# A change to a kernel

A Trainium2 kernel in raw Bass. Each change is traced through the code before it is run; then its result is given, and at the end why.

## The inputs

From the reference program:

~~~python
D_MODEL = 2048
BATCH = 1
SEQ = 256
DEPTH = 2
HEAD_DIM = 128
N_HEADS_A = D_MODEL // HEAD_DIM
N_KV_A = 4
ROT_DIM = HEAD_DIM // 4
IDX_HEADS = 16
IDX_DIM = 64
IDX_ROT = IDX_DIM // 4
TOPK_MAX = 256
N_HEADS_B = D_MODEL // HEAD_DIM
N_KV_B = 4
BLOCK_Q = 128
PLE_DIM = 256
ROPE_THETA = 500000.0
LN_EPS = 1e-5
N_A_LAYERS = DEPTH // 2
N_B_LAYERS = DEPTH - N_A_LAYERS
ALPHA = (2.0 * DEPTH) ** 0.25
BETA = (8.0 * DEPTH) ** -0.25
WIDTH_A = N_HEADS_A * HEAD_DIM
KVW_A = N_KV_A * HEAD_DIM
SPLITS_A = tuple(int(c) for c in np.cumsum([WIDTH_A, KVW_A, KVW_A, WIDTH_A, IDX_HEADS * IDX_DIM, IDX_DIM]))
COLS_A = WIDTH_A + 2 * KVW_A + WIDTH_A + IDX_HEADS * IDX_DIM + IDX_DIM + IDX_HEADS
WIDTH_B = N_HEADS_B * HEAD_DIM
KVW_B = N_KV_B * HEAD_DIM
DEPTH_2 = 1
MIX_WIDTH = D_MODEL
MLA_WIDTH = D_MODEL // 2
HGRN_WIDTH = MIX_WIDTH - MLA_WIDTH
MLA_HEADS = 8
MLA_V_DIM = MLA_WIDTH // MLA_HEADS
MLA_NOPE_DIM = 128
MLA_ROPE_DIM = 64
MLA_Q_RANK = D_MODEL // 4
N_MOD = 6
def setup_inputs(seed=0):
    out = dict(first_inputs(seed))
    for name, value in second_inputs(seed + 1).items():
        if name != "x":
            out[name + "_2"] = value
    return out
def setup_inputs(seed=0):
    import zlib
    import numpy as np
    out = dict(_drawn_inputs(seed))
    spreads = {}
    factors = {'b_mod_2': 3.718,
     'post_mix_g_2': 4.153,
     'pre_mlp_g_2': 4.052,
     'post_mlp_g_2': 4.531,
     'q_norm_g_2': 8.0,
     'kv_norm_g_2': 8.0,
     'hgrn_norm_g_2': 18.612,
     'hgrn_lb_logits_fwd_2': 4.75,
     'hgrn_lb_logits_bwd_2': 4.359}
    for name, (base, spread) in spreads.items():
        noise = np.random.default_rng([zlib.crc32(name.encode()), seed]).standard_normal(out[name].shape)
        drawn = base * np.exp(spread * noise) if base else spread * noise
        out[name] = __import__('jax').numpy.asarray(drawn.astype(out[name].dtype))
    for name, factor in factors.items():
        out[name] = (out[name] * factor).astype(out[name].dtype)
    return out
~~~

## The kernel

This version passes the check below. Parts that the changes do not touch are left out, as marked.

~~~python
from collections import defaultdict, namedtuple
from contextlib import ExitStack
import concourse.bass as bass
from concourse import mybir
F32 = mybir.dt.float32
F32R = mybir.dt.float32r
I32 = mybir.dt.int32
U8 = mybir.dt.uint8
ACT = mybir.ActivationFunctionType
ALU = mybir.AluOpType
AXX = mybir.AxisListType.X
P = 128
RB = 2
T = RB * P
D = 2048
# ... lines 16 to 19 left out
GROUP = NH // NKV
# ... lines 21 to 25 left out
LN_EPS, RMS_EPS = 1e-5, 1e-6
# ... lines 27 to 66 left out
    for n, (name, units, mods, kq, width) in enumerate(STAGES):
# ... lines 68 to 81 left out
PLAN = plan()
def raw_plan():
    at, slots, counts, before = 0, [], [], []
    last, n = [-1] * 4, [0] * 4
    for st in PLAN.values():
        places = range(3 if st.name in THREE_RAW else 4)
        for _ in range(4 * st.units + sum(st.mods)):
# ... lines 89 to 95 left out
    return slots, counts, before, sorted((last[k], k) for k in range(4))
RAW_SLOT, RAW_COUNT, RAW_BEFORE, RAW_LAST = raw_plan()
def quarter_at(st, u, j):
    return st.q0[u] + j + LEAD[st.mods[u]][j]
def slot(st, u, j):
    return (st.r0[u] + j) % RING
# ... lines 102 to 106 left out
class Lane:
# ... lines 108 to 110 left out
    def at(self, key="step"):
        return self.base.get(key, 0) + self.n[key]
    def did(self, ins):
        ins.then_inc(self.step, 1)
        self.n["step"] += 1
    def sync(self):
        self.eng.wait_ge(self.step, self.at())
    def link(self, ins):
        self.did(ins)
        self.sync()
    def loop(self, count, per, body, first=0):
# ... lines 122 to 152 left out
def crossed(x, half, flip=False):
    (plane, _), d = x.ap[1], 0
# ... lines 155 to 157 left out
def build(nc, d, out):
    ctx = ExitStack()
    with ctx:
# ... lines 161 to 163 left out
        def _(eng):
            sync_program(nc, eng, m, d, out)
        @block.gpsimd
        def _(eng):
            pool_program(nc, eng, m, d)
        @block.scalar
        def _(eng):
            scalar_program(nc, eng, m, d)
        @block.vector
        def _(eng):
            vector_program(nc, eng, m, d)
        @block.tensor
        def _(eng):
            tensor_program(nc, eng, m, d)
def memory(nc, ctx, d, out):
# ... lines 179 to 183 left out
    def sem(name):
        return ctx.enter_context(nc.semaphore(name))
    arena = nc.alloc_sbuf_tensor("arena", [P, WORDS], F32)
    base = nc.lookup_mloc(arena).addr
    def at(name, word, shape, dt=F32):
# ... lines 189 to 203 left out
    m.hi, m.lo = sb("w_high", [P, RING, 2048], F32R), sb("w_low", [P, RING, 2048], F32R)
    m.xh, m.xl = sb("x_high", [P, KT, T], F32R), sb("x_low", [P, KT, T], F32R)
    m.const = sb("const", [P, NCONST])
    m.ident, m.ones = m.const[:, C_IDENT:C_IDENT + P], m.const[:, C_ONES:C_ONES + P]
# ... lines 208 to 214 left out
    m.st = sb("stats", [P, RB, 4, 6])
    m.mv = sb("mean_var", [P, 2 * RB, 2])
    m.rstd = sb("rstd", [P, 2 * RB])
    m.msq = sb("mean_square", [P, 2 * RB])
    m.x_sq = sb("x_square_sums", [P, RB, 4])
    m.dummy = sb("credit_word", [P, 1])
    m.res = at("residual", 0, [P, RB, D])
# ... lines 222 to 299 left out
    m.mix = at("mix", 4096, [P, RB, D])
    m.x_ga = at("x_row_gate", 8192, [P, D])
    m.x_pg = at("x_row_post", 10240, [P, D])
    m.x_g1 = at("x_row_gain", 12288, [P, D])
    m.x_sc = at("x_row_scale", 14336, [P, D])
    m.x_sh = at("x_row_shift", 16384, [P, D])
# ... lines 306 to 318 left out
    m.s_raw_used = sem("raw_used")
    m.s_w_high = sem("w_high")
    m.s_w_used = sem("w_used")
    m.s_x_high_ready = sem("x_high_ready")
    m.s_x_low_ready = sem("x_low_ready")
    m.s_y_ready = sem("y_ready")
# ... lines 325 to 341 left out
    m.s_mod_stored = sem("mod_stored")
    m.s_pool_step = sem("pool_step")
    m.s_act_step = sem("act_step")
    m.s_dve_step = sem("dve_step")
# ... lines 346 to 351 stand in the diff
    m.s_ple_free = sem("ple_free")
    m.s_x4_ready = sem("x4_ready")
    m.s_mlp_done = sem("mlp_done")
    m.s_res2_landed = sem("res2_landed")
# ... lines 356 to 436 left out
    m.s_x_sq = sem("x_squares")
    m.s_x_added = sem("x_added")
# ... lines 439 to 448 left out
    m.s_h_oc = sem("h_oc")
    m.s_h_ms1 = sem("h_ms1")
    m.s_h_std = sem("h_std")
    m.s_g_free = [sem(f"product_free_{b}") for b in range(2)]
# ... lines 453 to 458 stand in the diff
        turn(i)
    tail(n - 1)
def rows(ap, n):
# ... lines 462 to 468 left out
def sync_program(nc, sp, m, d, out):
    lane = Lane(sp, m.s_pe_step)
    def load_quarter(st, u, j, src):
        at = quarter_at(st, u, j)
        if RAW_BEFORE[at] >= 0:
            sp.wait_ge(m.s_raw_used, RAW_BEFORE[at] + 5)
        k = RAW_SLOT[at]
        sp.dma_start(m.raw[:, k, 0:st.kq * st.width], src).then_inc(m.s_landed[k], 16)
    def load_tile(at, src):
        sp.wait_ge(m.s_raw_used, RAW_BEFORE[at] + 5)
        k = RAW_SLOT[at]
        sp.dma_start(m.raw[:, k, :], src).then_inc(m.s_landed[k], 16)
    def load_unit(name, u, after=()):
        st = PLAN[name]
# ... lines 483 to 489 left out
    def gemm(name, before_tail=None, next_too=True, after=()):
        st = PLAN[name]
        def turn(i):
            load_unit(name, 2 * i + 1, after)
            load_unit(name, 2 * i + 2, after)
# ... lines 495 to 577 left out
    mlp = PLAN["mlp"]
# ... lines 579 to 590 left out
    lane = Lane(pool, m.s_pool_step)
# ... lines 592 to 612 left out
    for rb in range(RB):
# ... lines 614 to 622 left out
def scalar_program(nc, act, m, d):
    lane = Lane(act, m.s_act_step)
    def high(st, u, js=range(4), aside=None):
# ... lines 626 to 633 left out
    def high_unit(name, u, js=range(4), aside=None):
        high(PLAN[name], u, js, aside)
# ... lines 636 to 643 left out
    def gemm(name, take, next_too=True, late=0, aside=None):
        st = PLAN[name]
        def by(u):
            return aside and (lambda j: aside(4 * u + j + 4 - RING))
        def turn(i):
            high_unit(name, 2 * i + 1, aside=by(2 * i))
            take(st, i, 0)
            high_unit(name, 2 * i + 2, aside=by(2 * i + 1))
            take(st, i, 1)
# ... lines 653 to 664 left out
    def keep(tile, col, func=ACT.Copy):
        def take(st, i, k):
            src = product(st, i, k)
            act.activation(tile[:, :, bass.ds(col + st.width * (2 * i + k), st.width)], src, func).then_inc(m.s_g_free[k], 1)
# ... lines 669 to 671 left out
    def high_columns(k0, uses):
        for q in range(uses):
            n = lane.n["T"]
            act.wait_ge(m.s_t_full[n % 2], n // 2 + 1)
# ... lines 676 to 684 stand in the diff
        high_unit("a_idx", 0, [c])
    mod_bias(0, MODS_FIRST)
    act.wait_ge(m.s_cond_landed, 16)
    act.activation(m.cond[:], m.cond[:], ACT.Silu).then_inc(m.s_cond_ready, 1)
# ... lines 689 to 693 left out
    def index_aside(b):
        if b == KEYS_AT:
            act.wait_ge(m.s_a_ktp, 1)
            act.activation(m.a_ikt[:], m.u[:, 1, 0:T], ACT.Copy).then_inc(m.s_a_k_copied, 1)
# ... lines 698 to 703 left out
        if 0 <= t < IDX_PAIRS:
            act.wait_ge(m.s_a_iqt, t + 1)
            act.activation(m.a_iqt[:, t % 2], m.t[:, 0, 0:T], ACT.Copy).then_inc(m.s_a_iqc, 1)
# ... lines 707 to 713 left out
    def a_scores_aside(b):
# ... lines 715 to 725 left out
        if 0 <= t < PAIRS:
            act.wait_ge(m.s_a_qtp, t + 1)
            act.activation(m.a_qt[:, t % 2], m.t[:, 0, :], ACT.Copy).then_inc(m.s_a_qtc, 1)
# ... lines 729 to 734 left out
    def group_high(c, transposed, done):
        act.wait_ge(transposed, c + 1)
        act.activation(m.xh[:, GROUP * c:GROUP * c + GROUP, :].rearrange("p (a k) t -> p a (k t)", a=2), m.pairs[c % 2][:], ACT.Copy).then_inc(done, 1)
    def probs_copied(c):
        for n in range(3):
# ... lines 740 to 743 left out
            act.activation(m.a_pt[c % 2][:, n], m.g[:, i % 4, :], ACT.Copy).then_inc(m.s_a_ptc, 1)
# ... lines 745 to 748 left out
    probs_copied(3)
    group_high(1, m.s_a_ogt, m.s_a_xh)
    group_high(2, m.s_a_ogt, m.s_a_xh)
    group_high(3, m.s_a_ogt, m.s_a_xh)
# ... lines 753 to 759 stand in the diff
            act.activation(m.ple_s[:, k], src, ACT.Sigmoid).then_inc(m.s_g_free[k], 1)
        gemm(name_ple, gate, late=2)
    def arriving(name):
        high_columns(0, 4)
        high_unit(name, 0, [3])
        high_columns(8, 4)
# ... lines 766 to 774 left out
    def scores_aside(b):
        if b == B_KEYS_AT:
            act.wait_ge(m.s_b_k_t, 1)
            act.activation(m.b_kt[:].rearrange("p (a k) t -> p a (k t)", a=2), m.t[:], ACT.Copy).then_inc(m.s_b_k_copied, 1)
        t = b - B_DOTS_AT
        if 0 <= t < PAIRS:
            act.wait_ge(m.s_b_z, t + 1)
            for hh, bank in enumerate((m.t[:, 1], m.u[:, 1])):
# ... lines 783 to 785 left out
                act.activation(m.b_z11[:, h:h + HD], bank[:, T:384], ACT.Copy, scale=HD ** -0.5).then_inc(m.s_b_zc, 1)
# ... lines 787 to 817 left out
    group_high(1, m.s_b_ogt, m.s_b_xh)
    weights(3)
    group_high(2, m.s_b_ogt, m.s_b_xh)
    group_high(3, m.s_b_ogt, m.s_b_xh)
# ... lines 822 to 828 stand in the diff
        keep(m.pf, 0, ACT.Sigmoid)(st, i, k)
        if (i, k) == (1, 0):
            act.wait_ge(m.s_h_lb, 2)
            act.activation(m.h_l0[:, :, 0], m.h_l0[:, :, 0], ACT.Sigmoid).then_inc(m.s_h_lbs, 1)
    gemm("c_f", forget, late=1)
    high_unit("c_hq", 0, [3])
# ... lines 835 to 847 left out
    def log_f_high(h):
# ... lines 849 to 853 left out
        act.activation(m.h_lfh[:], lf, ACT.Copy).then_inc(m.s_h_lfh, 1)
# ... lines 855 to 861 left out
    def heads_slot(n):
# ... lines 863 to 882 left out
        if p >= 0 and s == 5:
# ... lines 884 to 886 left out
            for rb in range(RB):
                squares = m.h_kt[:, 1, P * rb:P * rb + P] if p == HH - 1 else m.pf[:, rb, HD * p:HD * p + HD]
                act.activation(squares, bank[:, P * rb:P * rb + P], ACT.Square, accum_out=m.h_ms[:, rb, p:p + 1]).then_inc(m.s_h_sq, 1)
    def by_rows(name, first, tile, func, col, slots, ahead):
        st, done = PLAN[name], first
        for u in range(st.units):
            for j in range(4):
                for rb in range(RB):
                    if j == 3:
                        if rb == 0:
                            act.wait_ge(m.s_r_done, done + u + 1)
                        else:
                            act.wait_ge(m.s_w_used, 4 * (st.g0 + u) + 8)
                        act.activation(tile[:, rb, col + st.width * u:col + st.width * (u + 1)], m.g[:, rb, 0:st.width], func).then_inc(m.s_r_free[rb], 1)
                    slots(8 * (done + u) + 2 * j + rb)
                ahead(u, j)
    def ahead_of(name):
        st = PLAN[name]
        def ahead(u, j):
            if j == 0:
                high_unit(name, u, [3])
            elif u + 1 < st.units:
                high_unit(name, u + 1, [j - 1])
            else:
                high_unit(st.next, 0, [j - 1])
        return ahead
    log_f_high(0)
    by_rows("c_hi", 0, m.pv, ACT.Copy, 0, heads_slot, ahead_of("c_hi"))
# ... lines 915 to 921 stand in the diff
        act.wait_ge(m.s_m_pmt, q + 1)
        act.activation(m.xh[:, 2 * q:2 * q + 2, :], bank.rearrange("p (k t) -> p k t", k=2), ACT.Copy).then_inc(m.s_m_pmh, 1)
    uq, ukv = PLAN["uq"], PLAN["ukv"]
    def h_std(heads, n):
        act.wait_ge(m.s_h_ms1, n)
        act.activation(m.h_r[:, :, heads], m.h_ms[:, :, heads], ACT.Sqrt).then_inc(m.s_h_std, 1)
# ... lines 928 to 930 left out
    for j in range(4):
        act.wait_ge(m.s_w_used, 4 * uq.g0 + 4 + j + 1)
        act.activation(m.mq[:, :, 2 * j:2 * j + 2, 0:NOPE + ROPE],
                       m.g[:, 2 * (j % 2):2 * (j % 2) + 2, 0:384].rearrange("p r (h e) -> p r h e", h=2), ACT.Copy).then_inc(m.s_g_free[j % 2], 1)
# ... lines 935 to 942 left out
    for j in range(4):
        act.wait_ge(m.s_w_used, 4 * ukv.g0 + 4 + j + 1)
        act.activation(m.mkv[:, :, 512 * j:512 * j + 512], m.g[:, 2 * (j % 2):2 * (j % 2) + 2, :], ACT.Copy).then_inc(m.s_g_free[j % 2], 1)
# ... lines 946 to 950 left out
    def mla_slot(n):
# ... lines 952 to 967 left out
        if 0 <= h < MH and odd:
# ... lines 969 to 971 left out
            for rb in range(RB):
                act.activation(m.m_lg[:, rb], m.t[:, 1, T * rb:T * rb + T], ACT.Exp, scale=mscale, bias=m.m_nm[:, h % 2, rb:rb + 1],
                               accum_out=m.m_sum[:, h % 2, rb:rb + 1]).then_inc(m.s_m_p, 1)
    oh, om = PLAN["c_oh"], PLAN["c_om"]
    for b in range(8):
        u, j = divmod(b, 4)
        for rb in range(RB):
            mla_slot(2 * b + rb)
        if b % 2:
            k = (b // 2) % 2
            act.wait_ge(m.s_w_used, 4 * (oh.g0 + u) + 4 + j + 1)
            act.activation(m.mix[:, :, 512 * (b // 2):512 * (b // 2) + 512], m.g[:, 2 * k:2 * k + 2, :], ACT.Copy).then_inc(m.s_g_free[k], 1)
        st, v = (oh, b + 3) if b + 3 < 8 else (om, b - 5)
# ... lines 985 to 990 left out
    high(om, 1, [0])
    mla_slot(20)
    high(om, 1, [1, 2, 3])
    act.wait_ge(m.s_cond_landed, 32)
# ... lines 995 to 1009 stand in the diff
    def squares(q, k):
        act.wait_ge(m.s_w_used, 4 * (mlp.g0 + 8 * q + k) + 8)
        lane.did(act.activation(m.ur[:, k % 2], m.g[:, 2 * (k % 2):2 * (k % 2) + 2, :], ACT.Relu))
        act.wait_ge(m.s_act_step, lane.at())
        act.activation(m.ur[:, k % 2], m.ur[:, k % 2], ACT.Square).then_inc(m.s_g_free[k % 2], 1)
    def u_high(q, k):
        for half in range(2):
            b = (mlp_t0 + half) % 2
            act.wait_ge(m.s_t_full[b], (mlp_t0 + half) // 2 + 4 * q + k + 1)
            act.activation(m.uh[:, 4 * k + 2 * half:4 * k + 2 * half + 2, :], m.t[:, b, :].rearrange("p (k t) -> p k t", k=2), ACT.Copy)\
               .then_inc(m.s_x_high_ready, 1)
    mlp_t0 = lane.n["T"]
    def quarter(q, last):
        for k in range(8):
# ... lines 1024 to 1031 left out
            if last and k == 4:
                mod_store(3, MODS_MIXER, MODS_LAST)
            if 1 <= k <= 3:
                u_high(q, k - 1)
            if k < 7 or not last:
# ... lines 1037 to 1043 stand in the diff
    def low(st, u, js=range(4), aside=None):
        n = st.kq * st.width
        for j in js:
            at = quarter_at(st, u, j)
            dve.wait_ge(m.s_w_high, 4 * (st.g0 + u) + j + 1)
            r = slot(st, u, j)
            dve.tensor_tensor(m.lo[:, r, 0:n], m.raw[:, RAW_SLOT[at], 0:n], m.hi[:, r, 0:n].bitcast(F32), ALU.subtract).then_inc(m.s_raw_used, 1)
# ... lines 1051 to 1055 left out
    def low_unit(name, u, js=range(4), aside=None):
        low(PLAN[name], u, js, aside)
    def mod_tile(tile, at):
        dve.wait_ge(m.s_landed[RAW_SLOT[at]], 16 * RAW_COUNT[at])
        w = m.raw[:, RAW_SLOT[at], :]
        stt(w, w, 1.0, m.cond[:], ALU.mult, ALU.mult, accum_out=m.modc[:, tile:tile + 1]).then_inc(m.s_raw_used, 1)
    def mod_rows(part, first, last):
# ... lines 1063 to 1066 left out
        dve.tensor_tensor(m.modr[0:n, :], m.u[0:n, 0, 0:P], m.brow[0:n, :], ALU.add).then_inc(m.s_mod_row, 1)
    def product_done(st, i, k):
        dve.wait_ge(m.s_w_used, 4 * (st.g0 + 2 * i + k) + 8)
    def gemm(name, take=None, next_too=True, late=0, aside=None):
        st = PLAN[name]
# ... lines 1072 to 1076 left out
        def turn(i):
            low_unit(name, 2 * i + 1, aside=by(2 * i))
            after(i, 0)
            low_unit(name, 2 * i + 2, aside=by(2 * i + 1))
            after(i, 1)
# ... lines 1082 to 1090 left out
    def low_columns(k0, uses):
        for q in range(uses):
            n = lane.n["T"]
            dve.wait_ge(m.s_x_high_ready, lane.n["xh"] + 1)
            k = slice(k0 + 2 * q, k0 + 2 * q + 2)
            dve.tensor_tensor(m.xl[:, k, :], m.t[:, n % 2, :].rearrange("p (k t) -> p k t", k=2), m.xh[:, k, :].bitcast(F32), ALU.subtract)\
               .then_inc(m.s_t_free[n % 2], 1)
            lane.n["T"] += 1
            lane.n["xh"] += 1
    def products_kept(name):
        st = PLAN[name]
        used = st.s0 + PRODUCTS.get(name, st.units)
        for b in range(2):
            dve.wait_ge(m.s_g_free[b], used // 2 + 1)
    def rope(x, heads, half, rates, rb, tmp, out=None):
        out = x if out is None else out
        view = [m.cs[:, c, rb, rates:rates + half].unsqueeze(1).unsqueeze(1).broadcast_to((P, heads, 2, half)) for c in range(2)]
        halves = x.rearrange("p h (a e) -> p h a e", a=2)
        by = [tmp[:, c, 0:heads * 2 * half].rearrange("p (h a e) -> p h a e", h=heads, a=2) for c in range(2)]
        for c in range(2):
            lane.did(dve.tensor_tensor(by[c], halves, view[c], ALU.mult))
# ... lines 1112 to 1120 stand in the diff
        lane.sync()
    def mean_square():
# ... lines 1123 to 1128 stand in the diff
        for c in range(4):
            normalise(c)
            if c in (0, 3):
                low_unit(following, 0, [3 if c else 2])
            low_columns(4 * c, 2)
    for c in range(4):
        k = slice(4 * c, 4 * c + 4)
        dve.wait_ge(m.s_x_high_ready, c + 1)
        dve.tensor_tensor(m.xl[:, k, :], m.x0t[:, k, :], m.xh[:, k, :].bitcast(F32), ALU.subtract).then_inc(m.s_x_low_ready, 1)
# ... lines 1138 to 1142 left out
    for rb in range(RB):
# ... lines 1144 to 1152 left out
    dve.tensor_scalar(m.turns[:], m.turns[:], -1.0, 1.5707963267948966, ALU.mult, ALU.add).then_inc(m.s_angles_ready, 1)
# ... lines 1154 to 1157 left out
    for rb in range(RB):
# ... lines 1159 to 1192 left out
    for rb in range(RB):
# ... lines 1194 to 1199 left out
        for lg, first, last in ((lg0, 0, P), (lg1, P, 384)):
# ... lines 1201 to 1209 left out
    def head_low(bank, h):
        xl, xh = (x[:, bass.ds(h, 1), :].rearrange("p k t -> p (k t)") for x in (m.xl, m.xh))
        return dve.tensor_tensor(xl, m.t[:, bank, T:2 * T], xh.bitcast(F32), ALU.subtract)
    def group_low(c, high_ready, done):
        dve.wait_ge(high_ready, c + 1)
        xl, xh = (x[:, GROUP * c:GROUP * c + GROUP, :].rearrange("p (a k) t -> p a (k t)", a=2) for x in (m.xl, m.xh))
# ... lines 1216 to 1237 left out
    def norm_and_embed(name_out, name_ple, layer):
        def add(st, i, k):
# ... lines 1240 to 1243 left out
            stt(m.res[:, :, chunk(u)], m.res[:, :, chunk(u)], ALPHA, m.g[:, 2 * k:2 * k + 2, :], ALU.mult, ALU.add).then_inc(m.s_g_free[k], 1)
            dve.wait_ge(m.s_g_free[k], s + 2)
            for rb in range(RB):
                lane.did(dve.bn_stats(m.st[:, rb, u, :], m.res[:, rb, chunk(u)]))
        gemm(name_out, add, late=2)
        lane.sync()
# ... lines 1250 to 1256 stand in the diff
                lane.did(stt(x[rb], x[rb], m.mv[:, rb, 0:1], m.row_g[:, chunk(c)], ALU.subtract, ALU.mult))
            lane.sync()
            for rb in range(RB):
                stt(x[rb], x[rb], m.rstd[:, rb:rb + 1], m.row_b[:, chunk(c)], ALU.mult, ALU.add).then_inc(m.s_y_ready, 1)
                lane.n["y"] += 1
        arriving(layer_normed, name_ple)
        dve.wait_ge(m.s_y_ready, lane.n["y"])
        def embed(st, i, k):
# ... lines 1265 to 1272 left out
            dve.wait_ge(m.s_g_free[k], s + 2)
            dve.wait_ge(m.s_ple_full, 4 * layer + u + 1)
            dve.tensor_tensor(m.ple_s[:, k], m.ple_s[:, k], m.u[:], ALU.mult).then_inc(m.s_ple_free, 1)
            dve.wait_ge(m.s_ple_free, 4 * layer + u + 2)
            ins = dve.tensor_tensor(x, x, m.ple_s[:, k], ALU.add)
            if layer == 0:
                ins.then_inc(m.s_y_ready, 1)
# ... lines 1280 to 1349 left out
    def normed(x, gain, shift, out, following):
        def scaled(c):
            for rb in range(RB):
                lane.did(stt(out[:, rb, chunk(c)], x[:, rb, chunk(c)], m.rstd[:, rb:rb + 1], gain[:, chunk(c)], ALU.mult, ALU.mult))
            lane.sync()
            o = out[:, :, chunk(c)]
            dve.tensor_tensor(o, o, shift[:, chunk(c)].unsqueeze(1).broadcast_to((P, RB, 512)), ALU.add).then_inc(m.s_y_ready, 1)
            lane.n["y"] += 1
        arriving(scaled, following)
# ... lines 1359 to 1365 stand in the diff
        dve.wait_ge(m.s_h_lbs, 1)
        f = m.pf[:, :, 512 * u:512 * u + 512]
        bound = m.h_l0[:, u // 2, 0, 512 * (u % 2):512 * (u % 2) + 512].unsqueeze(1).broadcast_to((P, RB, 512))
        lane.link(dve.tensor_scalar(m.h_t[:], f, -1.0, 1.0, ALU.mult, ALU.add))
        lane.link(dve.tensor_tensor(m.h_t[:], m.h_t[:], bound, ALU.mult))
        dve.tensor_tensor(f, f, m.h_t[:], ALU.add).then_inc(m.s_h_fr, 1)
    def forget(st, i, k):
        if (i, k) == (0, 1):
            dve.wait_ge(m.s_h_rows, 64)
            for dr in range(2):
                bound = m.h_l0[:, dr, 0]
                dve.tensor_tensor(bound, bound, m.h_l0[:, dr, 1], ALU.subtract).then_inc(m.s_h_lb, 1)
# ... lines 1378 to 1400 left out
    def decayed(h, group):
        dve.wait_ge(m.s_h_ex, 4 * h + 2 * group + 2)
        for l in range(4):
            half = P >> (4 * group + l)
# ... lines 1405 to 1444 left out
    def mla_norm(n):
        if n == MLA_STD_SLOT - 1:
# ... lines 1447 to 1452 left out
            for s, n0 in parts:
                for rb in range(RB):
                    lane.did(dve.bn_aggr(m.mv[:, n0 + rb, :], m.st[:, rb, n0 // RB:n0 // RB + 1, :]))
            lane.sync()
# ... lines 1457 to 1463 stand in the diff
                    if n0 + rb < 2 * RB - 1:
                        lane.did(ins)
            ins.then_inc(m.s_m_norm, 1)
        if n == MLA_STD_SLOT + 4:
            lane.link(dve.memset(m.m_krd[:], 0.0))
# ... lines 1469 to 1484 left out
    for q, bank in enumerate((m.u[:, 0], m.u[:, 1], m.g[:, 3])):
        dve.wait_ge(m.s_m_pmh, q + 1)
        k = slice(2 * q, 2 * q + 2)
        dve.tensor_tensor(m.xl[:, k, :], bank.rearrange("p (k t) -> p k t", k=2), m.xh[:, k, :].bitcast(F32), ALU.subtract).then_inc(m.s_m_pml, 1)
# ... lines 1489 to 1525 left out
    for rb in range(RB):
# ... lines 1527 to 1533 left out
    def mla_slot(n):
# ... lines 1535 to 1549 left out
        if 0 <= h - 2 < MH and not odd:
            c = h - 2
            dve.wait_ge(m.s_m_xh, c + 1)
            dve.tensor_tensor(m.xl[:, c, :], m.u[:, 1, T:2 * T], m.xh[:, c, :].bitcast(F32), ALU.subtract).then_inc(m.s_m_done, 1)
    oh, om = PLAN["c_oh"], PLAN["c_om"]
# ... lines 1555 to 1561 left out
    def add_mix(b):
        k = b % 2
        dve.wait_ge(m.s_w_used, 4 * om.g0 + 4 + b + 1)
        x = m.mix[:, :, chunk(b % 4)]
        dve.tensor_tensor(x, x, m.g[:, 2 * k:2 * k + 2, :], ALU.add).then_inc(m.s_g_free[k], 1)
        dve.wait_ge(m.s_g_free[k], (om.s0 + b) // 2 + 2)
# ... lines 1568 to 1573 stand in the diff
    for k in range(2):
        dve.wait_ge(m.s_g_free[k], om.s0 // 2 + 1)
    add_mix(0)
    low(om, 0, [3])
# ... lines 1578 to 1584 left out
    add_mix(3)
    low(om, 1, [2])
    add_mix(4)
    low(om, 1, [3])
    add_mix(5)
# ... lines 1590 to 1623 stand in the diff
    def hidden_low(q, k):
        for half in range(2):
            b = (t0 + half) % 2
            dve.wait_ge(m.s_x_high_ready, x0 + 8 * q + 2 * k + half + 1)
            s = slice(4 * k + 2 * half, 4 * k + 2 * half + 2)
            dve.tensor_tensor(m.ul[:, s, :], m.t[:, b, :].rearrange("p (k t) -> p k t", k=2), m.uh[:, s, :].bitcast(F32), ALU.subtract)\
               .then_inc(m.s_t_free[b], 1)
    def hidden_quarter(q, last):
        for k in range(8):
# ... lines 1633 to 1644 left out
            if k >= 4:
# ... lines 1646 to 1650 left out
                dve.wait_ge(m.s_w_used, 4 * (mlp.g0 + 8 * q + k) + 8)
# ... lines 1652 to 1654 left out
                ins.then_inc(m.s_g_free[k % 2], 1)
                if last:
                    dve.wait_ge(m.s_g_free[k % 2], mlp.s0 // 2 + 4 * q + k // 2 + 2)
                    for rb in range(RB):
                        lane.did(dve.bn_stats(m.st[:, rb, k - 4, :], m.y[:, rb, chunk(k - 4)]))
    def gain_chunk(c):
        y = m.y[:, :, chunk(c)]
        lane.did(dve.tensor_tensor(y, y, m.z_pg[:, chunk(c)].unsqueeze(1).broadcast_to((P, RB, 512)), ALU.mult))
    for q in range(4):
        hidden_quarter(q, q == 3)
    lane.sync()
# ... lines 1666 to 1672 stand in the diff
            stt(x, m.y[:, rb, chunk(c)], m.rstd[:, rb:rb + 1], x, ALU.mult, ALU.add).then_inc(m.s_mlp_done, 1)
def tensor_program(nc, pe, m, d):
    lane = Lane(pe, m.s_pe_step)
    def quarter(st, u, j, pair, x0, first, last, xh=m.xh, xl=m.xl, middle=None):
        pe.wait_ge(m.s_raw_used, quarter_at(st, u, j) + 5)
        for kk in range(st.kq):
            if middle and kk == st.kq // 2:
                middle()
            for rb in range(RB):
                a, w = slice(P * rb, P * rb + P), (slot(st, u, j), slice(st.width * kk, st.width * kk + st.width))
                bank = m.g[:, 2 * pair + rb, 0:st.width]
                parts = ((xh, m.hi), (xh, m.lo), (xl, m.hi))
                for n, (x, wt) in enumerate(parts):
# ... lines 1686 to 1691 stand in the diff
            quarter(st, u, j, pair, 4 * j, j == 0, j == 3, xh, xl)
            if aside:
                aside(j)
    def gemm(name, after=None, first=None, aside=None):
        st = PLAN[name]
        def pair(i, first=None):
# ... lines 1698 to 1706 left out
    def mod_turn(first, last):
        n = last - first
        pe.transpose(m.u[0:n, 0, 0:P], m.modc[:, first:last], m.ident).then_inc(m.s_mod_turned, 1)
    def bank_for_columns():
        n = lane.n["T"]
        pe.wait_ge(m.s_t_free[n % 2], n // 2 + 1)
        lane.n["T"] += 1
        return n % 2
    def blocks(b, src):
        for kt in range(2):
            for rb in range(RB):
                ins = pe.transpose(m.t[:, b, T * kt + P * rb:T * kt + P * rb + P], src(kt, rb), m.ident)
        ins.then_inc(m.s_t_full[b], 1)
    def columns(x, uses, y_total=0, per_chunk=0):
        base = lane.n["y"]
        for q in range(uses):
            if per_chunk:
                pe.wait_ge(m.s_y_ready, base + per_chunk * (q // 2 + 1))
# ... lines 1725 to 1727 left out
    def arriving(x, y_total, per_chunk):
        def go(st):
            n, y = lane.n["T"], lane.n["y"]
            pe.wait_ge(m.s_g_free[0], st.s0 // 2 + 1)
            def arrive(c):
                if per_chunk:
                    pe.wait_ge(m.s_y_ready, y + per_chunk * (c + 1))
                for q in (2 * c, 2 * c + 1):
                    blocks(bank_for_columns(), lambda kt, rb: x[:, rb, T * q + P * kt:T * q + P * kt + P])
            arrive(0)
            for c in range(4):
                for b in range(2):
                    pe.wait_ge(m.s_t_free[b], (n + 2 * c + 2 + 1 - b) // 2 + 1)
# ... lines 1741 to 1746 stand in the diff
            pe.wait_ge(m.s_t_free[b], (n + 1 - b) // 2 + 1)
    def pieces(dst, src, n, sem):
        for a in range(n):
            ins = pe.transpose(dst(a), src(a), m.ident)
        ins.then_inc(sem, 1)
    def first_columns(st):
        pe.wait_ge(m.s_g_free[0], st.s0 // 2 + 1)
# ... lines 1754 to 1816 left out
        for n, (lg, first) in enumerate(((lg0, 0), (lg1, 0), (lg1, P))):
# ... lines 1818 to 1854 left out
    def groups_arriving(done, last_columns):
        def go(st):
            for j in range(4):
                pe.wait_ge(done, j + 1)
                quarter(st, 0, j, 0, 4 * j, j == 0, j == 3)
                if j == 0:
                    last_columns()
# ... lines 1862 to 1908 left out
    def later_sums(c):
        pe.wait_ge(m.s_b_spr, 2 * c + 2)
        first, second = m.b_sp[c], m.b_sp2[c]
# ... lines 1912 to 1971 left out
    def heads_slot(n):
# ... lines 1973 to 2019 left out
        if p >= 0 and s == 5:
# ... lines 2021 to 2024 left out
            pe.wait_ge(m.s_r_free[RB - 1], 1 + p // 4)
            for blk in range(RB):
                for k in range(RB):
# ... lines 2028 to 2040 stand in the diff
            for j in range(4):
                pe.wait_ge(m.s_raw_used, quarter_at(st, u, j) + 5)
                for rb in range(RB):
                    if j == 0 and first + u:
                        pe.wait_ge(m.s_r_free[rb], first + u)
                    ins = half(st, u, j, m.g[:, rb], rb, 4 * j, j == 0, j == 3)
                    if rb:
                        ins.then_inc(m.s_w_used, 1)
# ... lines 2049 to 2056 left out
    for q, bank in enumerate((m.u[:, 0], m.u[:, 1], m.g[:, 3])):
        for kt in range(2):
# ... lines 2059 to 2062 left out
    for rb in range(RB):
# ... lines 2064 to 2072 left out
    for st, x0 in ((uq, 0), (ukv, 4)):
# ... lines 2074 to 2132 left out
    oh, om = PLAN["c_oh"], PLAN["c_om"]
    for b in range(8):
        u, j = divmod(b, 4)
        k = (b // 2) % 2
        if b % 2 == 0:
            pe.wait_ge(m.s_g_free[k], (oh.s0 + b // 2) // 2 + 1)
        pe.wait_ge(m.s_raw_used, quarter_at(oh, u, j) + 5)
        for rb in range(RB):
            ins = half(oh, u, j, m.g[:, 2 * k + rb], rb, 8 + 4 * (b % 2), b % 2 == 0, b % 2 == 1)
            if rb:
# ... lines 2143 to 2149 stand in the diff
        if j == 0:
            pe.wait_ge(m.s_m_done, 4 + 4 * u + 2)
        pe.wait_ge(m.s_raw_used, quarter_at(om, u, j) + 5)
        for rb in range(RB):
            ins = half(om, u, j, m.g[:, 2 * k + rb], rb, 4 * u, True, True)
            if rb:
# ... lines 2156 to 2163 stand in the diff
        for half in range(2):
            b = (t0 + half) % 2
            pe.wait_ge(m.s_t_free[b], (t0 + half) // 2 + 4 * q + k + 1)
            blocks(b, lambda kt, rb: m.ur[:, k % 2, rb, T * half + P * kt:T * half + P * kt + P])
    def hidden_quarter(q, first=None, last=False):
        for k in range(8):
# ... lines 2170 to 2172 left out
            elif k == 4:
                pe.wait_ge(m.s_g_free[0], mlp.s0 // 2 + 4 * q + 3)
                for j in range(4):
                    if j == 2:
                        hidden_columns(q, 3)
                    for half in range(2):
                        pe.wait_ge(m.s_t_free[(t0 + half) % 2], (t0 + half) // 2 + 4 * q + j + 2)
# ... lines 2180 to 2188 left out
def shape_constants():
# ... lines 2190 to 2201 left out
    def level(l):
        half = P >> l
# ... lines 2204 to 2290 left out
~~~

## The check

Each version is built for the chip and then run in the instruction-level simulator with its race detector on. The run must end, and the outputs must be finite and agree with the reference within bounds. A version can fail by a data race, a semaphore race, a deadlock, NaN or inf, wrong values, a read of memory that it has not written, or a refusal by the build. The simulator fills memory that was never written with NaN and refuses most reads of bytes that still belong to an earlier tile.

## Change 1, to the kernel above

~~~diff
--- before.py
+++ after.py
@@ -346,6 +346,9 @@
     m.s_pe_step = sem("pe_step")
     m.s_angles_ready = sem("angles_ready")
     m.s_sin_ready = sem("sin_ready")
+    m.s_first_rows = sem("first_rows_whole")
+    m.s_first_gate = sem("first_rows_gate")
+    m.s_om_rows = sem("mix_rows_whole")
     m.s_var_ready = sem("var_ready")
     m.s_std_ready = sem("std_ready")
     m.s_ple_full = sem("ple_full")
@@ -453,6 +456,8 @@
     m.s_t_full = [sem(f"transposed_full_{b}") for b in range(2)]
     m.s_t_free = [sem(f"transposed_free_{b}") for b in range(2)]
     return m
+ROWS_TWO = ((0, 0), (0, 1), (1, 0), (1, 1), (0, 2), (1, 2), (0, 3), (1, 3))
+ROWS_THREE = ((0, 0), (0, 1), (0, 2), (1, 0), (1, 1), (1, 2), (0, 3), (1, 3))
 def gemm_turns(st, turn, tail):
     n = st.units // 2
     for i in range(n - 1):
@@ -676,9 +681,18 @@
             act.activation(m.xh[:, k0 + 2 * q:k0 + 2 * q + 2, :], m.t[:, n % 2, :].rearrange("p (k t) -> p k t", k=2), ACT.Copy)\
                .then_inc(m.s_x_high_ready, 1)
             lane.n["T"] += 1
-    def std(n, columns=RB):
-        act.wait_ge(m.s_var_ready, n)
-        act.activation(m.rstd[:, 0:columns], m.msq[:, 0:columns], ACT.Sqrt).then_inc(m.s_std_ready, 1)
+    def std(first=0, last=RB):
+        lane.n["var"] += 1
+        act.wait_ge(m.s_var_ready, lane.n["var"])
+        act.activation(m.rstd[:, first:last], m.msq[:, first:last], ACT.Sqrt).then_inc(m.s_std_ready, 1)
+    def row_high(items, some):
+        for i in some:
+            rb, c = items[i]
+            n = lane.n["T"]
+            act.wait_ge(m.s_t_full[n % 2], n // 2 + 1)
+            act.activation(m.xh[:, 4 * c:4 * c + 4, P * rb:P * rb + P], m.t[:, n % 2, :].rearrange("p (k t) -> p k t", k=4), ACT.Copy)\
+               .then_inc(m.s_x_high_ready, 1)
+            lane.n["T"] += 1
     for c in range(4):
         act.wait_ge(m.s_xt_landed[c], 16)
         act.activation(m.xh[:, 4 * c:4 * c + 4, :], m.x0t[:, 4 * c:4 * c + 4, :], ACT.Copy).then_inc(m.s_x_high_ready, 1)
@@ -753,7 +767,7 @@
     high_unit("a_out", 0, [3])
     def norm_and_embed(name_out, name_ple, layer):
         gemm(name_out, nothing, late=1)
-        std(layer + 1)
+        std()
         arriving(name_ple)
         def gate(st, i, k):
             src = product(st, i, k)
@@ -822,7 +836,7 @@
     high_unit("b_out", 0, [3])
     norm_and_embed("b_out", "ple1", 1)
     high_unit("c_f", 0, [2])
-    std(3)
+    std()
     arriving("c_f")
     act.wait_ge(m.s_res_stored, 16)
     def forget(st, i, k):
@@ -915,7 +929,7 @@
     def with_norm(n):
         heads_slot(n)
         if n == MLA_STD_SLOT:
-            std(4, 2 * RB)
+            std(0, 2 * RB)
     by_rows("c_mla", 2, m.pm, ACT.Copy, 0, heads_slot, ahead_of("c_mla"))
     by_rows("c_hg", 4, m.pg, ACT.Silu, 0, with_norm, ahead_of("c_hg"))
     for q, bank in enumerate((m.u[:, 0], m.u[:, 1], m.g[:, 3])):
@@ -995,15 +1009,22 @@
     act.activation(m.cond[:], m.cond[:], ACT.Silu).then_inc(m.s_cond_ready, 1)
     act.wait_ge(m.s_gain_rows_landed, 64)
     act.activation(m.x_sc[:], m.x_sc[:], ACT.Identity, bias=1.0).then_inc(m.s_x_scale, 1)
-    high_unit("mlp", 0, [0, 1])
-    std(5)
+    high_unit("mlp", 0, [0])
+    def whole(rb):
+        std(rb, rb + 1)
+        for c in range(4):
+            act.wait_ge(m.s_x_added, 4 * rb + c + 1)
+            act.activation(m.mix[:, rb, 512 * c:512 * c + 512], m.res[:, rb, 512 * c:512 * c + 512], ACT.Square, accum_out=m.x_sq[:, rb, c:c + 1]).then_inc(m.s_x_sq, 1)
+        std(rb, rb + 1)
+    whole(0)
+    high_unit("mlp", 0, [1])
+    row_high(ROWS_THREE, [0, 1])
     high_unit("mlp", 0, [2])
-    for c in range(4):
-        for rb in range(RB):
-            act.wait_ge(m.s_x_added, 2 * c + rb + 1)
-            act.activation(m.mix[:, rb, 512 * c:512 * c + 512], m.res[:, rb, 512 * c:512 * c + 512], ACT.Square, accum_out=m.x_sq[:, rb, c:c + 1]).then_inc(m.s_x_sq, 1)
-    std(6)
-    arriving("mlp")
+    row_high(ROWS_THREE, [2])
+    whole(1)
+    row_high(ROWS_THREE, [3, 4])
+    high_unit("mlp", 0, [3])
+    row_high(ROWS_THREE, [5, 6, 7])
     mlp = PLAN["mlp"]
     def mlp_high(q, k, js=range(4)):
         high(mlp, 8 * q + k, js)
@@ -1037,7 +1058,7 @@
                 mlp_high(q, k + 1, [3])
     for q in range(4):
         quarter(q, q == 3)
-    std(7)
+    std()
 def vector_program(nc, dve, m, d):
     lane = Lane(dve, m.s_dve_step)
     stt = dve.scalar_tensor_tensor
@@ -1112,9 +1133,19 @@
         lane.sync()
         lane.did(dve.tensor_tensor(out[:, :, 0:half], by[0][:, :, 0, :], by[1][:, :, 1, :], ALU.subtract))
         lane.link(dve.tensor_tensor(out[:, :, half:2 * half], by[1][:, :, 0, :], by[0][:, :, 1, :], ALU.add))
-    def inverse_std(n, columns=RB):
-        dve.wait_ge(m.s_std_ready, n)
-        lane.link(dve.reciprocal(m.rstd[:, 0:columns], m.rstd[:, 0:columns]))
+    def inverse_std(first=0, last=RB):
+        lane.n["std"] += 1
+        dve.wait_ge(m.s_std_ready, lane.n["std"])
+        lane.link(dve.reciprocal(m.rstd[:, first:last], m.rstd[:, first:last]))
+    def row_low(items, i):
+        rb, c = items[i]
+        n = lane.n["T"]
+        dve.wait_ge(m.s_x_high_ready, lane.n["xh"] + 1)
+        k, t = slice(4 * c, 4 * c + 4), slice(P * rb, P * rb + P)
+        dve.tensor_tensor(m.xl[:, k, t], m.t[:, n % 2, :].rearrange("p (k t) -> p k t", k=4), m.xh[:, k, t].bitcast(F32), ALU.subtract)\
+           .then_inc(m.s_t_free[n % 2], 1)
+        lane.n["T"] += 1
+        lane.n["xh"] += 1
     def spread(n_chunks):
         for rb in range(RB):
             lane.did(dve.bn_aggr(m.mv[:, rb, :], m.st[:, rb, 0:n_chunks, :]))
@@ -1123,6 +1154,10 @@
         mean, var = m.mv[:, 0:RB, 0], m.mv[:, 0:RB, 1]
         lane.link(dve.tensor_tensor(m.msq[:, 0:RB], mean, mean, ALU.mult))
         stt(m.msq[:, 0:RB], m.msq[:, 0:RB], RMS_EPS, var, ALU.add, ALU.add).then_inc(m.s_var_ready, 1)
+    def row_mean_square(rb):
+        mean, var = m.mv[:, rb, 0:1], m.mv[:, rb, 1:2]
+        lane.link(dve.tensor_tensor(m.msq[:, rb:rb + 1], mean, mean, ALU.mult))
+        stt(m.msq[:, rb:rb + 1], m.msq[:, rb:rb + 1], RMS_EPS, var, ALU.add, ALU.add).then_inc(m.s_var_ready, 1)
     def chunk(c):
         return slice(512 * c, 512 * c + 512)
     def arriving(normalise, following):
@@ -1250,7 +1285,7 @@
         spread(4)
         dve.tensor_scalar(m.msq[:, 0:RB], m.mv[:, 0:RB, 1], LN_EPS, None, ALU.add).then_inc(m.s_var_ready, 1)
         dve.wait_ge(m.s_rows_landed, 32 * (layer + 1))
-        inverse_std(layer + 1)
+        inverse_std()
         def layer_normed(c):
             x = [m.res[:, rb, chunk(c)] for rb in range(RB)]
             for rb in range(RB):
@@ -1359,7 +1394,7 @@
     lane.sync()
     spread(4)
     mean_square()
-    inverse_std(3)
+    inverse_std()
     normed(m.res, m.c_g1, m.c_sh, m.c_h, "c_f")
     def forget_gates(u):
         dve.wait_ge(m.s_g_free[u % 2], PLAN["c_f"].s0 // 2 + u // 2 + 2)
@@ -1457,7 +1492,7 @@
             lane.link(dve.tensor_tensor(m.msq[:], m.mv[:, :, 0], m.mv[:, :, 0], ALU.mult))
             stt(m.msq[:], m.msq[:], RMS_EPS, m.mv[:, :, 1], ALU.add, ALU.add).then_inc(m.s_var_ready, 1)
         if n == MLA_STD_SLOT + 1:
-            inverse_std(4, 2 * RB)
+            inverse_std(0, 2 * RB)
             for s, n0 in parts:
                 for rb in range(RB):
                     ins = stt(m.pm[:, rb, s], m.pm[:, rb, s], m.rstd[:, n0 + rb:n0 + rb + 1], m.m_rg[:, s], ALU.mult, ALU.mult)
@@ -1568,6 +1603,17 @@
         if b >= 4:
             for rb in range(RB):
                 lane.did(dve.bn_stats(m.st[:, rb, b % 4, :], m.mix[:, rb, chunk(b % 4)]))
+    def add_row(b, rb):
+        k, c = b % 2, b % 4
+        x = m.mix[:, rb, chunk(c)]
+        if rb == 0:
+            dve.wait_ge(m.s_om_rows, b - 5)
+            lane.link(dve.tensor_tensor(x, x, m.g[:, 2 * k, :], ALU.add))
+        else:
+            dve.wait_ge(m.s_w_used, 4 * om.g0 + 4 + b + 1)
+            dve.tensor_tensor(x, x, m.g[:, 2 * k + 1, :], ALU.add).then_inc(m.s_g_free[k], 1)
+            dve.wait_ge(m.s_g_free[k], (om.s0 + b) // 2 + 2)
+        lane.did(dve.bn_stats(m.st[:, rb, c, :], x))
     mla_slot(16)
     low(om, 0, [2])
     mla_slot(17)
@@ -1590,34 +1636,64 @@
     def mix_gain(c):
         x = m.mix[:, :, chunk(c)]
         lane.did(dve.tensor_tensor(x, x, m.x_pg[:, chunk(c)].unsqueeze(1).broadcast_to((P, RB, 512)), ALU.mult))
+    def mix_gain_row(rb, c):
+        x = m.mix[:, rb, chunk(c)]
+        lane.did(dve.tensor_tensor(x, x, m.x_pg[:, chunk(c)], ALU.mult))
+    def whole(rb):
+        lane.sync()
+        lane.link(dve.bn_aggr(m.mv[:, rb, :], m.st[:, rb, 0:4, :]))
+        row_mean_square(rb)
+        for c in (2, 3):
+            mix_gain_row(rb, c)
+        inverse_std(rb, rb + 1)
+        for c in range(4):
+            x = m.res[:, rb, chunk(c)]
+            stt(x, m.mix[:, rb, chunk(c)], m.rstd[:, rb:rb + 1], x, ALU.mult, ALU.add).then_inc(m.s_x_added, 1)
+    def second(rb):
+        dve.wait_ge(m.s_x_sq, 4 * rb + 4)
+        lane.link(dve.tensor_reduce(m.msq[:, rb:rb + 1], m.x_sq[:, rb, :], AXX, ALU.add))
+        dve.tensor_scalar(m.msq[:, rb:rb + 1], m.msq[:, rb:rb + 1], 1.0 / D, RMS_EPS, ALU.mult, ALU.add).then_inc(m.s_var_ready, 1)
+        inverse_std(rb, rb + 1)
+    def mlp_normed(rb, c):
+        o = m.mix[:, rb, chunk(c)]
+        lane.link(stt(o, m.res[:, rb, chunk(c)], m.rstd[:, rb:rb + 1], m.x_g1[:, chunk(c)], ALU.mult, ALU.mult))
+        dve.tensor_tensor(o, o, m.x_sh[:, chunk(c)], ALU.add).then_inc(m.s_y_ready, 1)
+        lane.n["y"] += 1
     dve.wait_ge(m.s_x_gains, 1)
     lane.sync()
     mix_gain(0)
+    add_row(6, 0)
     mix_gain(1)
-    add_mix(6)
-    lane.sync()
-    mix_gain(2)
+    add_row(7, 0)
+    dve.wait_ge(m.s_res2_landed, 16)
+    whole(0)
     low_unit("mlp", 0, [0])
-    add_mix(7)
-    lane.sync()
-    spread(4)
-    mean_square()
-    mix_gain(3)
-    dve.wait_ge(m.s_res2_landed, 16)
-    inverse_std(5)
-    lane.sync()
-    for c in range(4):
-        for rb in range(RB):
-            x = m.res[:, rb, chunk(c)]
-            stt(x, m.mix[:, rb, chunk(c)], m.rstd[:, rb:rb + 1], x, ALU.mult, ALU.add).then_inc(m.s_x_added, 1)
-    low_unit("mlp", 0, [1])
-    dve.wait_ge(m.s_x_sq, 2 * 4)
-    lane.link(dve.tensor_reduce(m.msq[:, 0:RB], m.x_sq[:], AXX, ALU.add))
-    dve.tensor_scalar(m.msq[:, 0:RB], m.msq[:, 0:RB], 1.0 / D, RMS_EPS, ALU.mult, ALU.add).then_inc(m.s_var_ready, 1)
-    inverse_std(6)
+    add_row(6, 1)
+    second(0)
     dve.wait_ge(m.s_x_gains, 2)
     dve.wait_ge(m.s_rows2_landed, 64)
-    normed(m.res, m.x_g1, m.x_sh, m.mix, "mlp")
+    mlp_normed(0, 0)
+    mlp_normed(0, 1)
+    row_low(ROWS_THREE, 0)
+    low_unit("mlp", 0, [1])
+    row_low(ROWS_THREE, 1)
+    mlp_normed(0, 2)
+    add_row(7, 1)
+    row_low(ROWS_THREE, 2)
+    whole(1)
+    low_unit("mlp", 0, [2])
+    second(1)
+    mlp_normed(1, 0)
+    mlp_normed(1, 1)
+    row_low(ROWS_THREE, 3)
+    mlp_normed(1, 2)
+    row_low(ROWS_THREE, 4)
+    mlp_normed(0, 3)
+    row_low(ROWS_THREE, 5)
+    low_unit("mlp", 0, [3])
+    row_low(ROWS_THREE, 6)
+    mlp_normed(1, 3)
+    row_low(ROWS_THREE, 7)
     mlp = PLAN["mlp"]
     dve.wait_ge(m.s_cond_ready, 2)
     t0, x0 = lane.n["T"], lane.n["xh"]
@@ -1666,7 +1742,7 @@
     spread(4)
     mean_square()
     gain_chunk(3)
-    inverse_std(7)
+    inverse_std()
     for c in range(4):
         for rb in range(RB):
             x = m.res[:, rb, chunk(c)]
@@ -1686,6 +1762,15 @@
                     ins = pe.matmul(bank, x[:, x0 + kk, a], wt[(slice(None),) + w],
                                     start=first and kk == 0 and n == 0, stop=last and kk == st.kq - 1 and n == 2)
         ins.then_inc(m.s_w_used, 1)
+    def half(st, u, j, bank, rb, x0, first, last, middle=None, at=1):
+        for kk in range(st.kq):
+            if middle and kk == at:
+                middle()
+            w = (slot(st, u, j), slice(st.width * kk, st.width * kk + st.width))
+            for n, (x, wt) in enumerate(((m.xh, m.hi), (m.xh, m.lo), (m.xl, m.hi))):
+                ins = pe.matmul(bank[:, 0:st.width], x[:, x0 + kk, P * rb:P * rb + P], wt[(slice(None),) + w],
+                                start=first and kk == 0 and n == 0, stop=last and kk == st.kq - 1 and n == 2)
+        return ins
     def unit(st, u, half_s, pair, xh=m.xh, xl=m.xl, aside=None):
         pe.wait_ge(m.s_g_free[pair], half_s + 1)
         for j in range(4):
@@ -1741,6 +1826,31 @@
                 quarter(st, 0, c, 0, 4 * c, c == 0, c == 3, middle=(lambda: arrive(c + 1)) if c < 3 else None)
             lane.n["y"] += y_total
         return go
+    def rows_arriving(x, items):
+        n, y = None, None
+        def turn(i):
+            rb, c = items[i]
+            pe.wait_ge(m.s_y_ready, y + i + 1)
+            b = bank_for_columns()
+            for kt in range(4):
+                ins = pe.transpose(m.t[:, b, P * kt:P * kt + P], x[:, rb, 512 * c + P * kt:512 * c + P * kt + P], m.ident)
+            ins.then_inc(m.s_t_full[b], 1)
+        def begin():
+            nonlocal n, y
+            n, y = lane.n["T"], lane.n["y"]
+            turn(0)
+        def go(st):
+            if n is None:
+                begin()
+            pe.wait_ge(m.s_g_free[0], st.s0 // 2 + 1)
+            for i, (rb, c) in enumerate(items):
+                pe.wait_ge(m.s_t_free[(n + i) % 2], (n + i) // 2 + 2)
+                pe.wait_ge(m.s_raw_used, quarter_at(st, 0, c) + 5)
+                ins = half(st, 0, c, m.g[:, rb], rb, 4 * c, c == 0, c == 3, (lambda: turn(i + 1)) if i + 1 < len(items) else None, 1 if i < 2 else 2)
+                if (1 - rb, c) in items[:i]:
+                    ins.then_inc(m.s_w_used, 1)
+            lane.n["y"] += len(items)
+        return begin, go
     def columns_split():
         n = lane.n["T"]
         for b in range(2):
@@ -2028,13 +2138,6 @@
                     ins = pe.matmul(bank[:, P * blk:P * blk + P], m.h_at[:, p % 2, 2 * k + blk, :], m.pv[:, k, HD * p:HD * p + HD],
                                     start=k == 0, stop=k == 1)
             ins.then_inc(m.s_h_o, 1)
-    def half(st, u, j, bank, rb, x0, first, last):
-        for kk in range(st.kq):
-            w = (slot(st, u, j), slice(st.width * kk, st.width * kk + st.width))
-            for n, (x, wt) in enumerate(((m.xh, m.hi), (m.xh, m.lo), (m.xl, m.hi))):
-                ins = pe.matmul(bank[:, 0:st.width], x[:, x0 + kk, P * rb:P * rb + P], wt[(slice(None),) + w],
-                                start=first and kk == 0 and n == 0, stop=last and kk == st.kq - 1 and n == 2)
-        return ins
     def by_rows(name, first, slots):
         st = PLAN[name]
         for u in range(st.units):
@@ -2143,7 +2246,7 @@
                 ins.then_inc(m.s_w_used, 1)
             mla_slot(2 * b + rb)
     rest = list(range(16, MLA_FIRST_SLOT + 2 * MH + 4))
-    for b in range(8):
+    for b in range(6):
         u, j = divmod(b, 4)
         k = j % 2
         pe.wait_ge(m.s_g_free[k], (om.s0 + b) // 2 + 1)
@@ -2156,8 +2259,13 @@
                 ins.then_inc(m.s_w_used, 1)
             if rest:
                 mla_slot(rest.pop(0))
+    for rb in range(RB):
+        for j in range(2, 4):
+            pe.wait_ge(m.s_g_free[j % 2], (om.s0 + 4 + j) // 2 + 1)
+            pe.wait_ge(m.s_raw_used, quarter_at(om, 1, j) + 5)
+            half(om, 1, j, m.g[:, 2 * (j % 2) + rb], rb, 4, True, True).then_inc(m.s_w_used if rb else m.s_om_rows, 1)
     mlp = PLAN["mlp"]
-    first = arriving(m.mix, 4, 1)
+    _, first = rows_arriving(m.mix, ROWS_THREE)
     t0 = lane.n["T"] + 8
     def hidden_columns(q, k):
         pe.wait_ge(m.s_g_free[k % 2], mlp.s0 // 2 + 4 * q + k // 2 + 2)
~~~

### Trace

1. Hunks in order.
 - `memory`: three semaphores, of which only `s_om_rows` is used in the diff. Two item tables follow.
 - ScalarE: `std(first,last)` now counts by `lane.n["var"]`. `row_high` is new. The mlp head becomes `whole(0)`, `whole(1)` and eight row items.
 - VectorE: `inverse_std` counts by `lane.n["std"]`. `row_low`, `row_mean_square`, `add_row`, `whole`, `second` and `mlp_normed` are new. The sequence from `add_mix(6)` on is rewritten.
 - TensorE: `half` moves up and gains `middle`. `rows_arriving` replaces `arriving` for mlp. om quarters 6 and 7 go row block by row block.

2. Counts of var and std. VectorE increments `s_var_ready` for the two layers (1, 2), `mean_square` (3), mla (4), row 0 twice (5, 6), row 1 twice (7, 8) and the last (9). ScalarE's `std` calls run in the same order: layers, `c_f`, `std(0, 2 * RB)`, `whole(0)` twice, `whole(1)` twice, last. `inverse_std` follows the same nine. The counts agree.

3. om tail on TensorE. For rb=0, j=2 and j=3 write banks g[0] and g[2] and increment `s_om_rows` to 1 and 2. For rb=1 they write g[1] and g[3] and increment `s_w_used`. Gates: `s_g_free[0] >= (om.s0+6)//2+1` comes from `add_mix(4)`, and the one for j=3 from `add_mix(5)`; both precede on VectorE. The rb=1 pass repeats gates already met, so it needs nothing from `add_row`. `add_row(6,0)` waits `b-5` = 1 and `add_row(7,0)` waits 2, matching. Could VectorE's read of g[0] collide with the write of g[1]? Each is 512 fp32, a 2 KiB bank of its own; the Trainium skill's PSUM page puts collisions at the same bank and quadrant. No collision.

4. `rest` loses four places for a call: 12 remain over b=0..5. Its upper limit uses an unprinted constant, but `if j == 0: pe.wait_ge(m.s_m_done, 4 + 4 * u + 2)` at b=4 requires `s_m_done` at ten, which must be reached with no more than the eight places before it in the passing kernel. ScalarE's last printed call is `mla_slot(20)`. Twelve suffices.

5. g_free into mlp. `add_row(6,1)` brings g_free[0] to om.s0//2+5, and with mlp.s0 = om.s0+8 the wait `st.s0 // 2 + 1` is the same number. Banks 0 and 1 are both read by then, since `add_row(6,0)` comes earlier and is linked. `add_row(7,1)` frees pair 1 likewise.

6. Item order. VectorE's `mlp_normed` calls are (0,0),(0,1),(0,2),(1,0),(1,1),(1,2),(0,3),(1,3), exactly `ROWS_THREE`; `turn(i)` waits y+i+1. Each turn fills 4·128 = 512 columns of one m.t bank. `row_high` and `row_low` read `(k t)` with k=4, t=128 and write `4c:4c+4`, `P*rb:`. Layouts agree. Eight uses keep `t0 = lane.n["T"] + 8` and the x_high total of eight.

7. Deadlock by hand, first items. VectorE: low 0, normed 0 and 1, `row_low` 0. TensorE: turn 0 after y 1; ScalarE `row_high` 0; `row_low` 0 frees the bank; half 0 runs with quarter 0 low, and its middle does turn 1 (y 2 present). VectorE low 1 needs ScalarE's high 1, issued before `row_high` 0. `row_low` 1 then runs. Half 1 does turn 2, needing y 3 = normed(0,2), issued before `row_low` 2. No cycle here.

8. Middle trip. After `row_low` 2, VectorE runs `whole(1)`; ScalarE has done high 2 and `row_high` 2 and reaches `whole(1)`. VectorE low 2, `second(1)`, normed (1,0),(1,1). Half 2 needs low 2 and `row_low` 2; its middle, turn 3, needs y 4. Both are ahead of `row_low` 3. Half 3 holds turn 4 (y 5). Progress continues.

9. Last trips. If the weight ring has three places, high 3 needs quarter 0 used, which `(1 - rb, c) in items[:i]` signals at half 3. ScalarE has by then done `row_high` 3 and 4, so half 3 can finish. `row_low` 5 follows high 3; low 3 follows `row_low` 5; half 6 needs low 3 and `row_low` 6, and turn 6 sits in half 5. Turn 7 in half 6 needs y 8, issued before `row_low` 7. With four places the wait is weaker. `s_w_used` gets four increments in quarter order, as before.

10. Overwrite of xh. Does `row_high` 0 overwrite `xh` while om matmuls read it? It waits `s_t_full` of a transpose issued after them; the Trainium skill's TensorE page says matmuls complete in program order. For later items each (rb,c) region is distinct. Closed.

11. mix, rstd and msq. `whole` begins with `lane.sync()`, covering `bn_stats` before the gain overwrites chunks 2 and 3; chunks 0 and 1 are covered by the sync before `mix_gain(0)`. `inverse_std`'s link covers the gains before the `stt` into res. ScalarE squares write mix row rb after `s_x_added`, whose `stt` is the last reader; `mlp_normed` rewrites it after `s_x_sq >= 4*rb+4`. The second `std` writes rstd[rb] after var_ready of `second`, behind all four adds. x_added totals 8 in the order `4*rb+c+1`. These are ordered. `add_row` with rb=1 waits on its own g_free increment before `bn_stats`, which covers the same-engine read after write that the VectorE page warns about.

12. Accumulation groups: rb 0 uses bank 0 and rb 1 bank 1, start at c=0 first product, stop at c=3. c=0 precedes the others in each row. Interleaved transposes use m.t, another tensor. Safe.

13. Moved waits: `s_res2_landed` now precedes low 0, and `s_rows2_landed` precedes low 1. Whether the sync queue issues those loads behind a raw load that needs these lows lies in left-out lines. On the printed lines no cycle shows. Build: `half` has the old callers' signature; `n`, `y` are nonlocal in `begin`; `go` reads `n` and `turn` reads `y`. The semaphore total cannot be formed.

14. No fault stands on the printed lines. The riskiest new access is mlp's first row half writing bank g[0] while om's products are drained; `pe.wait_ge(m.s_g_free[0], st.s0 // 2 + 1)` met by `add_row(6,1)` closes it. The remaining doubt is the earlier landing waits. The forecast is a pass.

Verdict before the run: it passes the check (chance of passing: 79 in 100).

### Result

The version passed the check. It also gave the right result on a Trainium2 chip.

## Why change 1 passed

A near version deadlocked:

~~~text
DeadlockException: Deadlock detected!
simulate(): machine quiescent with 29 timeline(s) still parked — deadlock:
  core 0 I-13086: parked on SemWait { wait: SyncWait { sync_type: semaphore, id: 248, ant_name: Some("transposed_free_0"), wait_mode: sem_ge_imm, wait_value: Some(21), wait_reg: None }, receive_overhead_ns: 12 }
  core 0 I-16553: parked on SemWait { wait: SyncWait { sync_type: semaphore, id: 96, ant_name: Some("barrier_Pool_Activation_PE_DVE_SP_gather"), wait_mode: sem_ge_imm, wait_value: Some(4), wait_reg: None }, receive_overhead_ns: 8 }
[cut]
~~~

From that version to this one:

~~~diff
--- before.py
+++ after.py
@@ -1021,6 +1021,7 @@
     row_high(ROWS_THREE, [0, 1])
     high_unit("mlp", 0, [2])
+    row_high(ROWS_THREE, [2])
     whole(1)
-    row_high(ROWS_THREE, [2, 3, 4])
+    row_high(ROWS_THREE, [3, 4])
     high_unit("mlp", 0, [3])
     row_high(ROWS_THREE, [5, 6, 7])
~~~

The easiest place to break is item 2, (0, 2), of `ROWS_THREE`, where three in-order programs meet. VectorE runs `row_low(ROWS_THREE, 2)` and then `whole(1)`. `row_low` waits on `s_x_high_ready`, which for this item comes from ScalarE's `row_high`. ScalarE's `whole(1)` opens with `std(1, 2)`, which waits for the `s_var_ready` that VectorE's `whole(1)` gives through `row_mean_square`. So ScalarE must issue `row_high(ROWS_THREE, [2])` ahead of `whole(1)`, and it does.

In the near version item 2 stood after `whole(1)`. ScalarE then waits for a variance that VectorE issues only after `row_low` 2, and `row_low` 2 waits for the `row_high` still queued behind that wait. TensorE is a victim: half 2 needs the increment of `s_t_free` that `row_low` 2 makes. That is likely the printed `transposed_free_0` wait for 21; the message does not name the ScalarE and VectorE waits, some of it being cut. The one moved item is the only difference between the two versions, so it pins the cause.

The deciding rule comes from the code: each engine's stream blocks at its own wait, so work queued behind a wait cannot satisfy it. The version also gave the right result on a Trainium2 chip.

The trace in hindsight. The forecast was right. Step 8 decided it: ScalarE "has done high 2 and row_high 2 and reaches whole(1)", with VectorE's `whole(1)` after `row_low` 2. That is the order the near version broke, though the step did not spell out the cycle that the reverse order makes. Step 14 named another access as the riskiest.

Step 4 rested on an unprinted slot constant, step 5 on `mlp.s0 = om.s0+8`, step 9 on an unprinted ring size, handled as a condition, and step 13 on left-out load lines. The pass settles the doubts of steps 4 and 13 for this version: the twelve slots suffice and the earlier landing waits close no cycle.

To carry over. When a pipeline is re-cut into row items across engines, check for each item that the producer's copy is issued before any wait on that engine whose increment the consumer gives only after using that item.
